# A change to a kernel

A Trainium2 kernel in Tile. Each change is traced through the code before it is run; then its result is given, and at the end why.

## The inputs

From the reference program:

~~~python
D_MODEL = 2048
BATCH = 1
SEQ = 256
DEPTH = 1
DEC_BATCH = 8
DEC_SEQ = 8
PAST_LEN = 2048
PAGE_SIZE = 128
D_MIX = D_MODEL
D_A = D_MIX // 2
A_HEADS = 8
A_EXPAND = 128
A_VDIM = D_A // A_HEADS
FORGET_DIM = A_HEADS * A_EXPAND
C_CONV = D_MIX - D_A
CONV_W = 31
CHUNK = 64
D_FF = 5632
MEM_LEN = 256
XA_HEADS = 4
XA_HDIM = 128
XA_DIM = XA_HEADS * XA_HDIM
D_IN = 2 * FORGET_DIM + 2 * D_A + 2 * C_CONV
EPS = 1e-6
FFN_RES = 0.5
kernel_name = 'hymba_hgrn2_conformer_macaron_step'
_drawn_inputs = setup_inputs
def setup_inputs(seed: int = 0) -> dict:
    key = jax.random.key(seed)
    ks = iter(jax.random.split(key, 48))
    def nrm(shape, scale):
        return scale * jax.random.normal(next(ks), shape, jnp.float32)
    def gain(shape):
        return 1.0 + nrm(shape, 0.05)
    return {
        'x_prompt': nrm((BATCH, SEQ, D_MODEL), 1.0),
        'x_sample': nrm((DEC_BATCH, DEC_SEQ, D_MODEL), 1.0),
        'mem_prompt': nrm((BATCH, MEM_LEN, D_MODEL), 1.0),
        'state_hgrn': nrm((DEPTH, DEC_BATCH, A_HEADS, A_EXPAND, A_VDIM), 0.1),
        'state_conv': nrm((DEPTH, DEC_BATCH, CONV_W - 1, C_CONV), 0.5),
        'cache_mem_k': nrm((DEPTH, DEC_BATCH, MEM_LEN, XA_HEADS, XA_HDIM), 1.0),
        'cache_mem_v': nrm((DEPTH, DEC_BATCH, MEM_LEN, XA_HEADS, XA_HDIM), 1.0),
        'norm_ffn1': gain((DEPTH, D_MODEL)),
        'ffn1_w_gate': nrm((DEPTH, D_MODEL, D_FF), D_MODEL ** -0.5),
        'ffn1_w_up': nrm((DEPTH, D_MODEL, D_FF), D_MODEL ** -0.5),
        'ffn1_w_down': nrm((DEPTH, D_FF, D_MODEL), D_FF ** -0.5),
        'norm_mix': gain((DEPTH, D_MODEL)),
        'w_in': nrm((DEPTH, D_MODEL, D_IN), D_MODEL ** -0.5),
        'hgrn_lb': nrm((DEPTH + 1, FORGET_DIM), 0.5),
        'hgrn_gnorm': gain((DEPTH, A_VDIM)),
        'conv_w': nrm((DEPTH, CONV_W, C_CONV), CONV_W ** -0.5),
        'conv_b': nrm((DEPTH, C_CONV), 0.02),
        'conv_ln_g': gain((DEPTH, C_CONV)),
        'conv_ln_b': nrm((DEPTH, C_CONV), 0.02),
        'w_out': nrm((DEPTH, D_MIX, D_MODEL), D_MIX ** -0.5),
        'norm_xattn': gain((DEPTH, D_MODEL)),
        'norm_mem': gain((DEPTH, D_MODEL)),
        'xattn_wq': nrm((DEPTH, D_MODEL, XA_DIM), D_MODEL ** -0.5),
        'xattn_wk': nrm((DEPTH, D_MODEL, XA_DIM), D_MODEL ** -0.5),
        'xattn_wv': nrm((DEPTH, D_MODEL, XA_DIM), D_MODEL ** -0.5),
        'xattn_wo': nrm((DEPTH, XA_DIM, D_MODEL), XA_DIM ** -0.5),
        'norm_ffn2': gain((DEPTH, D_MODEL)),
        'ffn2_w_gate': nrm((DEPTH, D_MODEL, D_FF), D_MODEL ** -0.5),
        'ffn2_w_up': nrm((DEPTH, D_MODEL, D_FF), D_MODEL ** -0.5),
        'ffn2_w_down': nrm((DEPTH, D_FF, D_MODEL), D_FF ** -0.5),
        'norm_final': gain((D_MODEL,)),
    }
def setup_inputs(seed=0):
    import zlib
    import numpy as np
    out = dict(_drawn_inputs(seed))
    spreads = {}
    factors = {'hgrn_gnorm': 3.158,
     'conv_b': 3.677,
     'conv_ln_b': 7.799,
     'norm_xattn': 8.0,
     'norm_ffn2': 3.359}
    for name, (base, spread) in spreads.items():
        noise = np.random.default_rng([zlib.crc32(name.encode()), seed]).standard_normal(out[name].shape)
        drawn = base * np.exp(spread * noise) if base else spread * noise
        out[name] = __import__('jax').numpy.asarray(drawn.astype(out[name].dtype))
    for name, factor in factors.items():
        out[name] = (out[name] * factor).astype(out[name].dtype)
    return out
~~~

## The kernel

This version passes the check below. Parts that the changes do not touch are left out, as marked.

~~~python
import contextlib
import dataclasses
import numpy as np
import concourse.bacc as bacc
import concourse.bass as bass
import concourse.tile as tile
from concourse import bass_utils, mybir
F32 = mybir.dt.float32
F32R = mybir.dt.float32r
U8 = mybir.dt.uint8
AF = mybir.ActivationFunctionType
ALU = mybir.AluOpType
AX = mybir.AxisListType
P = 128
DM = 2048
KT = DM // P
FF = 5632
FT = FF // P
NP = 256
NS = 64
T = NP + NS
NSEQ = 8
TS = 8
NH = 8
NC = 8
TAPS = 31
PAD = TAPS - 1
USEQ = PAD + TS
UW = PAD + NP + NSEQ * USEQ
XH = 4
MEM = 256
XCUTS = ((0, 1), (1, 2), (2, 4), (4, 6), (6, 8), (8, 12), (12, 16))
HEAD = 5
EPS = 1e-6
PARTS = [8, 8, 8, 8, 8, 4]
LEVELS = [(0, T), (1, T), (2, T), (4, T), (8, NP), (16, NP), (32, NP), (64, NP)]
V_NORM = {"ffn1": 0, "mix": 16, "xattn": 32, "mem": 48, "ffn2": 64, "final": 80}
V_LB = 96
V_GN = 112
V_CB = 113
V_LG = 121
V_LBIAS = 129
V_CW = 137
V_TOT = V_CW + TAPS * NC
G_TOT = 2 * 3 * FT + 8 + 48 + 16 + 4 + 4
CRATE = 1.5
HRATE = 1.2
OUTPARTS = [list(range(7)), list(range(8, 16)) + [7]]
def out_order():
    for part, tiles in enumerate(OUTPARTS):
        behind = 0 if part else 4
        order = [(n, kt) for n in range(behind) for kt in tiles[:-1]] + [(n, tiles[-1]) for n in range(behind)]
        order += [(n, kt) for n in range(behind, KT) for kt in tiles]
        for n, kt in order:
            yield n, kt, kt == tiles[0], kt == tiles[-1], part
def mixer_order():
    convs = [("c", i) for i in range(NC)]
    heads = [("h", i) for i in range(NH)]
    return convs[:1] + [p for pair in zip(convs[1:], heads) for p in pair] + heads[-1:]
def restride(ap, offset, dims):
    base = ap.ap
    return dataclasses.replace(ap, offset=ap.offset + offset, ap=[list(base[0])] + [list(d) for d in dims])
def hymba(tc, A, O):
    nc = tc.nc
    count = [0]
    def tl(pool, shape, dt, tag, bufs):
        count[0] += 1
        return pool.tile(shape, dt, tag=tag, name=f"{tag}_{count[0]}", bufs=bufs)
    def after(ins, first):
        tc.add_manual_dep(
            ins.ins,
            first.ins.name,
            mybir.DependencyInfo(mybir.DependencyClass.NoSync, mybir.DependencyReason.DATA),
            reason="accumulation",
        )
    with (
        tc.tile_pool(name="const", bufs=1) as cp,
        tc.tile_pool(name="main", bufs=1) as mp,
        tc.tile_pool(name="psum", bufs=1, space=bass.MemoryType.PSUM) as pp,
    ):
        def phase(name):
            return tc.tile_pool(name=name, bufs=1, reuse_waits="tile")
        def acc():
            return tl(pp, [P, 512], F32, "acc", 4)
        def sm():
            return tl(pp, [P, 512], F32, "sm", 4)
        vec = cp.tile([P, V_TOT], F32, name="vec")
        x0 = cp.tile([P, KT + T], F32, name="x0")
        xparts = [x0[:, KT:].unsqueeze(1)]
        for k0, k1 in XCUTS[1:]:
            xparts.append(cp.tile([P, k1 - k0, T], F32, name=f"x{k0}"))
        xs = [xp[:, k - k0, :] for (k0, k1), xp in zip(XCUTS, xparts) for k in range(k0, k1)]
        ones = cp.tile([P, P], F32, name="ones")
        ident = cp.tile([P, P], F32, name="ident")
        eps = cp.tile([P, 1], F32, name="eps")
        msk = cp.tile([P, len(LEVELS), T], U8, name="msk")
        vmask = cp.tile([P, 2], F32, name="vmask")
        sel = cp.tile([P, NS], F32, name="sel")
        at = [cp.tile([P, T], F32, name=f"at{i}") for i in range(2)]
        lb = cp.tile([P, NH], F32, name="lb")
        oml = cp.tile([P, NH], F32, name="oml")
        noml = cp.tile([P, NH], F32, name="noml")
        kT = cp.tile([P, XH, MEM], F32, name="kT")
        vM = cp.tile([P, 2, 512], F32, name="vM")
        rmem = []
        def norm(name, k):
            c = V_NORM[name] + k
            return vec[:, c : c + 1]
        def split(hi, lo, src):
            nc.scalar.copy(hi, src)
            nc.vector.tensor_tensor(lo, src, hi.bitcast(F32), ALU.subtract)
        def pair(tag, w=T):
            return (tl(mp, [P, w], F32R, tag + "h", 16), tl(mp, [P, w], F32R, tag + "l", 17 if tag == "h" else 16))
        fetched = [0]
        units = []
        upos = [0]
        ahead = [4]
        def load(cuts=(0, 1024), queue=nc.sync):
            raw = tl(mp, [P, 1024], F32, "raw", 3)
            g, u = divmod(fetched[0], 2)
            for a, b in zip(cuts, cuts[1:]):
                (nc.sync if a else queue).dma_start(raw[:, a:b], A["w"][g, :, u * 1024 + a : u * 1024 + b])
            fetched[0] += 1
            return raw
        def halves():
            units.append((tl(mp, [P, 1024], F32R, "whi", 4), tl(mp, [P, 1024], F32R, "wlo", 4)))
            return units[-1]
        early = []
        def fetch():
            with tc.high_priority():
                raw = early.pop(0) if early else load()
                split(*halves(), raw)
        def unit():
            while len(units) < 2 * G_TOT and len(units) < upos[0] + ahead[0]:
                fetch()
            u = units[upos[0]]
            units[upos[0]] = None
            upos[0] += 1
            return u
        queues = []
        def pump():
            for q in queues:
                q["due"] = q.get("due", 0) + q["rate"]
                while q["due"] >= 1:
                    q["due"] -= 1
                    while q["jobs"]:
                        try:
                            with tc.high_priority() if q.get("first") else contextlib.nullcontext():
                                next(q["jobs"][0])
                            break
                        except StopIteration:
                            q["jobs"].pop(0)
        def drain():
            while any(q["jobs"] for q in queues):
                pump()
            queues.clear()
        mms = [0]
        pace = [4]
        def tick(n):
            mms[0] += n
            if mms[0] >= pace[0]:
                mms[0] -= pace[0]
                pump()
        def mm3(out, w, kk, xh, xl, first, last):
            hi = w[0][:, kk * P : (kk + 1) * P]
            lo = w[1][:, kk * P : (kk + 1) * P]
            nc.tensor.matmul(out, hi, xh, start=first, stop=False)
            nc.tensor.matmul(out, hi, xl, start=False, stop=False)
            nc.tensor.matmul(out, lo, xh, start=False, stop=last)
            tick(1)
        def strip(xg, ps, between=None):
            for half in range(2):
                if half and between is not None:
                    between()
                w = unit()
                for kk in range(8):
                    k = half * 8 + kk
                    mm3(ps, w, kk, *xg[k], k == 0, k == KT - 1)
        def root(r, ps, n):
            v = tl(mp, [P, r.shape[-1]], F32, "sq", 2)
            a = sm()[:, : r.shape[-1]]
            nc.scalar.activation(r, ps, AF.Sqrt, bias=eps, scale=1.0 / n)
            nc.scalar.activation(v, ps, AF.Identity, bias=eps, scale=1.0 / n)
            nc.vector.reciprocal(r, r)
            nc.scalar.activation(a, r, AF.Square)
            nc.vector.scalar_tensor_tensor(a, v, -0.5, a, ALU.mult, ALU.mult)
            nc.vector.scalar_tensor_tensor(r, a, 1.5, r, ALU.add, ALU.mult)
        class Stat:
            def __init__(self, tail=False):
                self.n = 0
                self.tail = tail
            def add(self, x):
                if self.n == 0:
                    self.total = tl(mp, [P, T], F32, "ssq", 1)
                    nc.scalar.activation(self.total, x, AF.Square)
                else:
                    s = tl(mp, [P, T], F32, "sq", 2)
                    nc.scalar.activation(s, x, AF.Square)
                    if self.n < KT - 1 or not self.tail:
                        nc.vector.tensor_tensor(self.total, self.total, s, ALU.add)
                    else:
                        self.last = s
                self.n += 1
            def rstd(self):
                ps = sm()
                nc.tensor.matmul(ps[:, :T], ones, self.total, start=True, stop=not self.tail)
                if self.tail:
                    nc.tensor.matmul(ps[:, :T], ones, self.last, start=False, stop=True)
                r = tl(mp, [P, T], F32, "r", 1)
                root(r, ps[:, :T], DM)
                return r
        def scaled_split(k, name, gain=None):
            h, l = pair("xg")
            gain = norm(name, k) if gain is None else gain
            nc.scalar.activation(h, xs[k], AF.Copy, scale=gain)
            nc.vector.scalar_tensor_tensor(l, xs[k], gain, h.bitcast(F32), ALU.mult, ALU.subtract)
            return h, l
        def ffn(pool, xg, done, head, setup=None, close=None):
            def gate(pg, r):
                t = tl(pool, [P, T], F32, "fa", 2)
                nc.vector.tensor_tensor(t, pg[:, :T], r, ALU.mult)
                nc.scalar.activation(t, t, AF.Silu)
                nc.vector.tensor_tensor(t, t, r, ALU.mult)
                return t
            def up(pu, t):
                hp = pair("h")
                h = tl(pool, [P, T], F32, "fb", 2)
                nc.vector.tensor_tensor(h, pu[:, :T], t, ALU.mult)
                split(*hp, h)
                return hp
            for pi, np_ in enumerate(PARTS):
                last_part = pi == len(PARTS) - 1
                hs = []
                if pi == 0:
                    r, strips_ = head(xg)
                    for pg, pu in strips_:
                        t = gate(pg, r)
                        if pu is None:
                            pu = acc()
                            strip(xg, pu[:, :T])
                        hs.append(up(pu, t))
                while len(hs) < np_:
                    if last_part and close is not None:
                        close(len(hs))
                    pg = acc()
                    strip(xg, pg[:, :T])
                    t = gate(pg, r)
                    pu = acc()
                    strip(xg, pu[:, :T])
                    hs.append(up(pu, t))
                w = None
                if last_part and close is not None:
                    close(np_)
                late = []
                for n in range(KT):
# ... lines 256 to 258 left out
                    if last_part and n < 2:
                        late.append(ps)
                        for kk in range(np_ - 1):
                            mm3(ps[:, :T], w, n * np_ + kk, *hs[kk], kk == 0, False)
                        if n == 0:
                            continue
                        for m, ps in enumerate(late):
                            mm3(ps[:, :T], w, m * np_ + np_ - 1, *hs[np_ - 1], False, True)
                            nc.vector.scalar_tensor_tensor(xs[m], ps[:, :T], 0.5, xs[m], ALU.mult, ALU.add)
                            done(m)
                        continue
                    for kk in range(np_):
                        mm3(ps[:, :T], w, n * np_ % 8 + kk, *hs[kk], kk == 0, kk == np_ - 1)
                    nc.vector.scalar_tensor_tensor(xs[n], ps[:, :T], 0.5, xs[n], ALU.mult, ALU.add)
                    if last_part:
                        done(n)
                if pi == 0 and setup is not None:
                    setup(pool)
        def first_strips(xg):
            with tc.manual_schedule():
                nc.gpsimd.memset(ones, 1.0)
                nc.gpsimd.memset(eps, EPS)
                warm = sm()
                for _ in range(7):
                    nc.tensor.matmul(warm[:, :P], ones, ones, start=True, stop=True)
                table = cp.tile([P, 1], F32, name="table")
                nc.scalar.copy(table, eps)
                nc.sync.dma_start(x0, A["x"][:, : KT + T])
                def load_x(i, queue):
                    k0, k1 = XCUTS[i]
                    queue.dma_start(xparts[i].rearrange("p a b -> p (a b)"), A["x"][:, KT + k0 * T : KT + k1 * T])
                nblocks = KT * HEAD
                raws = [load((0, 256, 512, 1024), nc.scalar)]
                load_x(1, nc.sync)
                raws.append(load())
                load_x(2, nc.sync)
                raws.append(load())
                parts = list(range(3, len(XCUTS)))
                sq = []
                def x_tile(k):
                    if k:
                        xg.append(scaled_split(k, "ffn1", x0[:, k : k + 1]))
                    else:
                        h, l = pair("xg")
                        gain = x0[:, :1]
                        nc.vector.tensor_scalar(h, xs[0], gain, None, ALU.mult)
                        nc.vector.scalar_tensor_tensor(l, xs[0], gain, h.bitcast(F32), ALU.mult, ALU.subtract)
                        xg.append((h, l))
                def square(k):
                    if k == 0:
                        sq.append(tl(mp, [P, T], F32, "ssq", 1))
                        nc.scalar.activation(sq[0], xs[0], AF.Square)
                    else:
                        q = tl(mp, [P, T], F32, "sq", 2)
                        nc.scalar.activation(q, xs[k], AF.Square)
                        nc.vector.tensor_tensor(sq[0], sq[0], q, ALU.add)
                def cast(u, a, b):
                    if a == 0:
                        halves()
                    hi, lo = units[u]
                    split(hi[:, a:b], lo[:, a:b], raws[u][:, a:b])
                    if b == 1024:
                        if fetched[0] < nblocks // 8 + 4:
                            raws.append(load())
                        if parts:
                            load_x(parts.pop(0), nc.sync)
                        if len(raws) == 8:
                            nc.sync.dma_start(vec, A["vec"])
                work = []
# ... lines 328 to 332 left out
                for u in range(nblocks // 8 + 2):
                    step = 256 if u == 0 else 512 if u == 1 else 1024
                    for a in range(0, 1024, step):
                        work.append((u * 8 + a // P, 1, cast, (u, a, a + step)))
                work.sort(key=lambda z: z[:2])
                ps = [sm() for _ in range(2)] + [acc() for _ in range(HEAD - 2)]
                for i in range(nblocks):
                    while work and work[0][0] <= i + 8:
# ... lines 341 to 348 left out
                while work:
                    _, _, f, args = work.pop(0)
                    f(*args)
                early.extend(raws[len(units) :])
                tot = sm()
                nc.tensor.matmul(tot[:, :T], ones, sq[0], start=True, stop=True)
                r = tl(mp, [P, T], F32, "r", 1)
                root(r, tot[:, :T], DM)
            tc.no_sync_barrier()
            ps.append(None)
            return r, list(zip(ps[::2], ps[1::2]))
        mems = []
        def setup(fp):
            nc.sync.dma_start(ident, A["ident"])
            nc.sync.dma_start(vmask, A["vmask"])
            nc.sync.dma_start(sel, A["sel"])
            for i0 in range(0, len(LEVELS), 3):
                i1 = min(i0 + 3, len(LEVELS))
                t = tl(fp, [P, 3, T], F32, "t4k", 2)
                nc.sync.dma_start(t[:, : i1 - i0], A["msk"][:, i0:i1, :])
# ... lines 369 to 373 left out
            lmax = cp.tile([P, NH], F32, name="lmax")
            le0 = cp.tile([P, NH], F32, name="le0")
            le1 = cp.tile([P, NH], F32, name="le1")
            nc.vector.tensor_tensor(lmax, l0, l1, ALU.max)
            nc.vector.tensor_tensor(le0, l0, lmax, ALU.subtract)
            nc.vector.tensor_tensor(le1, l1, lmax, ALU.subtract)
            nc.scalar.activation(le0, le0, AF.Exp)
            nc.scalar.activation(le1, le1, AF.Exp)
            nc.vector.tensor_tensor(le1, le0, le1, ALU.add)
            nc.vector.reciprocal(le1, le1)
            nc.vector.tensor_tensor(lb, le0, le1, ALU.mult)
            nc.vector.tensor_scalar(oml, lb, -1.0, 1.0, ALU.mult, ALU.add)
            nc.vector.tensor_scalar(noml, lb, 1.0, None, ALU.subtract)
            mtot = tl(fp, [P, 1024], F32, "mtot", 1)
            for g in range(4):
                m = fp.tile([P, 4, MEM], F32, name=f"mem{g}")
                mems.append(m)
                flat = m.rearrange("p a b -> p (a b)")
                nc.sync.dma_start(flat, A["mem"][:, g, :])
                if g == 0:
                    nc.scalar.activation(mtot, flat, AF.Square)
                else:
                    s = tl(fp, [P, 1024], F32, "t4k", 2)
                    nc.scalar.activation(s, flat, AF.Square)
                    nc.vector.tensor_tensor(mtot, mtot, s, ALU.add)
            nc.vector.tensor_tensor(mtot[:, :512], mtot[:, :512], mtot[:, 512:], ALU.add)
            nc.vector.tensor_tensor(mtot[:, :MEM], mtot[:, :MEM], mtot[:, MEM:512], ALU.add)
            ps = sm()
            nc.tensor.matmul(ps[:, :MEM], ones, mtot[:, :MEM], start=True, stop=True)
            rmem.append(fp.tile([P, MEM], F32, name="rmem"))
            root(rmem[0], ps[:, :MEM], DM)
        with phase("ffn1") as fp:
            stat1 = Stat(True)
            mpairs = []
            def mem_tiles(n):
                for k in range(len(mpairs), n):
                    mx = mems[k // 4][:, k % 4, :]
                    nc.vector.scalar_tensor_tensor(mx, mx, norm("mem", k), rmem[0], ALU.mult, ALU.mult)
                    mpairs.append(pair("h", MEM))
                    split(*mpairs[k], mx)
            order = contextlib.ExitStack()
            def close(n):
                if n == PARTS[-1]:
                    order.enter_context(tc.manual_schedule(engines={mybir.EngineType.PE}))
                else:
                    mem_tiles(3 * n)
            ffn(fp, [], lambda n: stat1.add(xs[n]), first_strips, setup, close)
            mem_tiles(KT)
            pv = [acc() for _ in range(4)]
            xg = []
            for k in range(KT):
                mh, ml = mpairs[k]
                w = unit()
                for mt in range(2):
                    a = slice(mt * P, (mt + 1) * P)
                    for i in range(2):
                        b = slice(i * 512, i * 512 + 512)
                        ps = pv[2 * i + mt]
                        nc.tensor.matmul(ps, mh[:, a], w[0][:, b], start=k == 0, stop=False)
                        nc.tensor.matmul(ps, mh[:, a], w[1][:, b], start=False, stop=False)
                        nc.tensor.matmul(ps, ml[:, a], w[0][:, b], start=False, stop=k == KT - 1)
                if k == 2:
                    r = stat1.rstd()
                    for n in range(KT):
                        t = tl(fp, [P, T], F32, "gt", 2)
                        nc.vector.scalar_tensor_tensor(t, xs[n], norm("mix", n), r, ALU.mult, ALU.mult)
                        hp = pair("xg")
                        split(*hp, t)
                        xg.append(hp)
            for mt in range(2):
                nc.scalar.copy(vM[:, mt, :], pv[mt])
            nc.sync.dma_start(O["mv"], vM)
            kM = tl(fp, [P, 2, 512], F32, "t4k", 2)
            for mt in range(2):
                nc.scalar.copy(kM[:, mt, :], pv[2 + mt])
            nc.sync.dma_start(O["mk"], kM)
            order.close()
        with phase("mixer") as wk:
            def tmp(tag, bufs=2, w=T):
                return tl(wk, [P, w], F32, tag, bufs)
            ones_r = wk.tile([P, P], F32R, name="ones_r")
            nc.scalar.copy(ones_r, ones)
            qpad = wk.tile([P, NSEQ, 32], F32, name="qpad")
            nc.gpsimd.memset(qpad, 0.0)
            qks = wk.tile([P, 2, P], F32, name="qks")
            nc.gpsimd.memset(qks, 0.0)
            kpad = qks[:, 1, :]
            vpad = wk.tile([P, P], F32, name="vpad")
            nc.gpsimd.memset(vpad, 0.0)
            dws = [None] * NC
            csum = []
            oc = [None] * KT
            def keys():
                for h in range(XH):
                    ps = sm()
                    for mt in range(2):
                        s = slice(mt * P, (mt + 1) * P)
                        nc.tensor.transpose(ps[:, s], kM[:, mt, h * P : (h + 1) * P], ident)
                    nc.scalar.copy(kT[:, h, :], ps[:, :MEM])
            def conv_in(c):
                u = tl(wk, [P, UW], F32, "u", 3)
                nc.gpsimd.memset(u[:, :PAD], 0.0)
                nc.sync.dma_start(u[:, PAD + NP :], A["conv"][c])
                pa, pb = acc(), acc()
                strip(xg, pa[:, :T])
                if c == 0:
                    keys()
                strip(xg, pb[:, :T])
                us = u[:, PAD + NP :].rearrange("p (s j) -> p s j", j=USEQ)
# ... lines 483 to 491 left out
                nc.sync.dma_start(O["conv"][c], u[:, NP:])
                return u, us
            def conv_taps(c, u, us):
                dw = tl(mp, [P, T], F32, "hl", 17)
                ds = dw[:, NP:].rearrange("p (s j) -> p s j", j=TS)
                cb = vec[:, V_CB + c : V_CB + c + 1]
                c0 = V_CW + c * TAPS
                wide = restride(vec[:, c0 : c0 + TAPS], 0, [[0, 2], [0, TS], [1, TAPS]])
                for j in range(TAPS):
                    cw = vec[:, c0 + j : c0 + j + 1]
                    if j == 0:
                        nc.vector.tensor_scalar(dw[:, :NP], u[:, :NP], cw, cb, ALU.mult, ALU.add)
                    else:
                        nc.vector.scalar_tensor_tensor(dw[:, :NP], u[:, j : j + NP], cw, dw[:, :NP], ALU.mult, ALU.add)
                    if j % 8 == 7 or j == TAPS - 1:
                        g = j // 8
                        pr = tl(wk, [P, 2, TS, TAPS], F32, "taps", 1)
                        win = restride(us[:, 2 * g : 2 * g + 2, :], 0, [[USEQ, 2], [1, TS], [1, TAPS]])
                        nc.vector.tensor_tensor(pr, win, wide, ALU.mult)
# ... lines 511 to 515 left out
                if c == 0:
                    csum.append(tmp("csum", 1))
                    nc.scalar.copy(csum[0], dw)
                else:
                    nc.vector.tensor_tensor(csum[0], csum[0], dw, ALU.add)
            def conv_norm():
                ps = sm()
                nc.tensor.matmul(ps[:, :T], ones, csum[0], start=True, stop=True)
                mu = tmp("mu", 1)
                nc.scalar.mul(mu, ps[:, :T], 1.0 / (NC * P))
                vs = tmp("csum", 1)
                yield
                for c in range(NC):
                    nc.vector.tensor_tensor(dws[c], dws[c], mu, ALU.subtract)
                    if c == 0:
                        nc.scalar.activation(vs, dws[c], AF.Square)
                    else:
                        s = tl(mp, [P, T], F32, "sq", 2)
                        nc.scalar.activation(s, dws[c], AF.Square)
                        nc.vector.tensor_tensor(vs, vs, s, ALU.add)
                    yield
                for _ in range(7):
                    yield
                ps = sm()
                nc.tensor.matmul(ps[:, :T], ones, vs, start=True, stop=True)
                rs = tmp("mu", 1)
                root(rs, ps[:, :T], NC * P)
                yield
                for c in range(NC):
# ... lines 545 to 552 left out
                    oc[NH + c] = pair("h")
                    split(*oc[NH + c], dws[c])
                    yield
            def head_in(h):
                s0 = tl(wk, [P, NSEQ, P], F32, "t4", 3)
                nc.sync.dma_start(s0, A["s0"][h])
                pf = acc()
                strip(xg, pf[:, :T])
                f = tmp("f")
                nc.scalar.activation(f, pf[:, :T], AF.Sigmoid)
                qk = tl(wk, [P, 2 * T], F32, "qk", 2)
                q, k = qk[:, :T], qk[:, T:]
                nc.scalar.activation(k, f, AF.Identity, bias=oml[:, h : h + 1], scale=noml[:, h : h + 1])
# ... lines 566 to 573 left out
                vT = tmp("vT")
                nc.scalar.copy(vT[:, :P], pi[:, :P])
                nc.scalar.copy(vT[:, P:NP], restride(pi, NP - 1, [[-1, P]]))
                nc.scalar.copy(vT[:, NP:], pi[:, NP:T])
                late["v"] = vT
                pg = acc()
# ... lines 580 to 582 left out
                late["g"] = gt
            def spread(dst, src):
                nc.scalar.copy(restride(dst, 0, [[16, NSEQ], [1, TS]]), restride(src, 0, [[TS, NSEQ], [1, TS]]))
            def level_of(H):
                if H == 2:
                    return 8, [[16, NSEQ], [2, 2], [1, 2]], [[TS, NSEQ], [4, 2], [1, 2]]
                return (0 if H == 4 else 12), [[16, NSEQ], [1, 4]], [[TS, NSEQ], [1 if H == 4 else 2, 4]]
            def backwards(src, tag):
                out = tl(wk, [P, P], F32, tag, 1)
                nc.scalar.copy(out, restride(src, NP - 1, [[-1, P]]))
                return out
            def to_tokens(srcs, tag, bufs):
                ps = sm()
                n = len(srcs)
                for b, src in enumerate(srcs):
                    nc.tensor.transpose(ps[:, b * P : (b + 1) * P], src, ident)
                out = tl(wk, [P, n, P], F32, tag, bufs)
                nc.scalar.copy(out.rearrange("p a b -> p (a b)"), ps[:, : n * P])
                return out
            def head(h, s0, f, qk, late):
                q, k = qk[:, :T], qk[:, T:]
# ... lines 604 to 612 left out
                for i, (H, w) in enumerate(LEVELS):
# ... lines 614 to 617 left out
                    else:
# ... lines 619 to 625 left out
                        if w == T:
                            to, cols, toks = level_of(H)
                            nc.scalar.copy(restride(qks[:, 0, :], to, cols), restride(q, NP + H, toks))
                            nc.scalar.copy(restride(kpad, to, cols), restride(k, NP, toks))
                        if H == 8:
                            nc.tensor.matmul(g[:, P:NP], kpad, qks[:, 0, :], start=True, stop=True)
                    if H == 0:
                        nc.vector.tensor_tensor(q, q, f, ALU.mult)
                    else:
                        nb = w // (2 * H)
                        dst = restride(qk, H, [[T - H, 2], [2 * H, nb], [1, H]])
# ... lines 637 to 644 left out
                    if H == 0:
                        nc.vector.copy_predicated(a, msk[:, i, :], g[:, :T])
                    else:
                        nc.vector.copy_predicated(
                            *(restride(z, H, [[2 * H, P // H], [1, H]]) for z in (a, msk[:, i, :])),
# ... lines 650 to 659 left out
                f128 = foff - NP // P
                nc.scalar.copy(
                    restride(qpad.rearrange("p a b -> p (a b)"), 0, [[64, 4], [40, 2], [1, TS]]),
                    restride(q, NP, [[2 * TS, 4], [TS, 2], [1, TS]]),
# ... lines 664 to 669 left out
                for H in (1, 2):
                    to, cols, toks = level_of(H)
                    nc.scalar.copy(restride(vpad, to, cols), restride(v, NP, toks))
                vt = to_tokens((v[:, :P], v[:, P:NP], vpad), "vt", 2)
                vm = tl(wk, [P, 2, P], F32, "vm", 1)
                def masked():
                    for i in range(2):
                        nc.scalar.activation(vm[:, i, :], vt[:, 2, :], AF.Copy, scale=vmask[:, i : i + 1])
                def scaled():
                    for i in range(NSEQ):
                        nc.scalar.activation(s0[:, i, :], s0[:, i, :], AF.Copy, scale=fall[:, f8 + i : f8 + i + 1])
                if h < NH - 1:
                    masked()
                yield
                px = sm()
                for i2 in range(2):
                    for c in range(4):
# ... lines 687 to 695 left out
                        )
                xi = tl(wk, [P, P], F32, "xi", 1)
                nc.scalar.copy(xi, px[:, :P])
                yield
                if h == NH - 1:
                    yield
                po = sm()
                first = nc.tensor.matmul(po[:, :P], vt[:, 0, :], a[:, :P], start=True, stop=False, skip_group_check=True)
                def more(*args):
                    after(nc.tensor.matmul(*args, start=False, stop=True, skip_group_check=True), first)
                more(po[:, P:NP], vt[:, 1, :], a[:, P:NP])
                more(po[:, NP:T], vt[:, 2, :], a[:, NP:])
                more(po[:, NP:T], xi, sel)
                yield
                if h < NH - 1:
                    scaled()
                pu = sm()
                st = tl(wk, [P, 2, P], F32, "st", 1)
                for b in range(2):
                    nc.tensor.matmul(pu[:, b * P : (b + 1) * P], ket[:, b, :], vt[:, b, :], start=True, stop=True)
                yield
                nc.vector.tensor_copy(st[:, 0, :], pu[:, :P])
# ... lines 718 to 728 left out
                nc.scalar.activation(o2, po[:, :T], AF.Square)
                pn = [sm()[:, : 2 * P], sm()[:, : 2 * P], sm()[:, : 2 * P], acc()[:, : 2 * P]]
                for c in range(4):
                    rows = slice(32 * c, 32 * c + 32)
                    nc.tensor.matmul(
                        pn[c],
                        ket[rows, 2, :],
                        vm[rows].rearrange("p a b -> p (a b)"),
                        start=True,
                        stop=True,
                        tile_position=(32 * c, 0),
                    )
# ... lines 741 to 744 left out
                yield
                oh, ol = tl(wk, [P, T], F32R, "oh", 1), tl(wk, [P, T], F32R, "ol", 1)
                split(oh, ol, o2)
                yield
                ps = sm()
                nc.tensor.matmul(ps[:, :T], ones_r, oh, start=True, stop=False)
                nc.tensor.matmul(ps[:, :T], ones_r, ol, start=False, stop=True)
                root(o2, ps[:, :T], P)
                yield
                nc.vector.tensor_tensor(o2, po[:, :T], o2, ALU.mult)
                nc.vector.scalar_tensor_tensor(o2, o2, vec[:, V_GN : V_GN + 1], late["g"], ALU.mult, ALU.mult)
                oc[h] = pair("h")
                split(*oc[h], o2)
            hq = {"rate": HRATE, "jobs": []}
            cq = {"rate": CRATE, "jobs": []}
            queues.extend([hq, cq])
            for kind, i in mixer_order():
                if kind == "c":
                    cq["jobs"].append(conv_taps(i, *conv_in(i)))
                    if i == NC - 1:
                        cq["jobs"].append(conv_norm())
                else:
                    head_in(i)
            while len(hq["jobs"]) > 1:
                pump()
            order = contextlib.ExitStack()
            order.enter_context(tc.manual_schedule(engines={mybir.EngineType.PE}))
            hq["first"] = True
            stat = Stat(True)
            xg = []
            open_ = {}
            for i, (n, kt, first, last, part) in enumerate(out_order()):
                if part and queues:
                    drain()
                    order.close()
                if i % 8 == 0:
                    w = unit()
                if first:
                    open_[n] = acc()
                mm3(open_[n][:, :T], w, i % 8, *oc[kt], first, last)
                if last:
                    nc.vector.tensor_tensor(xs[n], open_.pop(n)[:, :T], xs[n], ALU.add)
                    if part:
                        xg.append(scaled_split(n, "xattn"))
                        stat.add(xs[n])
        with phase("xattn") as ap:
            scale = float(128.0**-0.5)
            roots = []
            qs = []
            qms = []
            os_ = []
            pm = ap.tile([P, 1024], F32, name="pm")
            nc.gpsimd.memset(pm, 0.0)
            for h in range(XH):
                qm = ap.tile([P, NSEQ, 32], F32, name=f"qm{h}")
                nc.gpsimd.memset(qm, 0.0)
                qms.append(qm)
            kv = {}
            def load_kv(name, j):
                for g in range(4):
                    t = tl(ap, [P, 1024], F32, "kv", 8)
                    nc.sync.dma_start(t, A[name][j, g])
                    kv[name, j, g] = t
            def exps(ps, out, n, sums):
                mx = tl(ap, [P, n], F32, f"mx{n}", 2)
                nc.vector.tensor_reduce(mx, ps, AX.X, ALU.max)
                nc.vector.tensor_scalar(mx, mx, -scale, None, ALU.mult)
                for j in range(n):
                    nc.scalar.activation(
                        out[:, j, :], ps[:, j, :], AF.Exp, bias=mx[:, j : j + 1], scale=scale, accum_out=sums[:, j : j + 1]
                    )
                nc.vector.reciprocal(sums, sums)
            def qstrip(h):
                ps = acc()
                strip(xg, ps[:, :T], (lambda: roots.append(stat.rstd())) if h == 0 else None)
                q = tl(ap, [P, T], F32, "q", XH)
                nc.vector.tensor_tensor(q, ps[:, :T], roots[0], ALU.mult)
                nc.gpsimd.tensor_copy(
                    restride(qms[h].rearrange("p a b -> p (a b)"), 0, [[128, 2], [40, 4], [1, TS]]),
                    restride(q, NP, [[32, 2], [TS, 4], [1, TS]]),
                )
                qs.append(q)
                os_.append(pair("h"))
            def attend(h):
                for _ in range(5 if h == 0 else 2):
                    yield
                ps = sm()
                for j in range(2):
                    nc.tensor.matmul(
                        ps[:, j * 256 : (j + 1) * 256], qs[h][:, j * P : (j + 1) * P], kT[:, h, :], start=True, stop=True
                    )
                pr = tl(ap, [P, 2, MEM], F32, "pr", 2)
                sums = tl(ap, [P, 2], F32, "sums", 2)
                exps(ps.rearrange("p (a b) -> p a b", a=2), pr, 2, sums)
# ... lines 839 to 841 left out
                yield
                pt = sm()
                for mc in range(2):
                    for j in range(2):
# ... lines 846 to 848 left out
                pT = tl(ap, [P, 2, NP], F32, "pT", 2)
                nc.scalar.copy(pT.rearrange("p a b -> p (a b)"), pt)
                yield
                po = sm()
                for mc in range(2):
                    nc.tensor.matmul(
                        po[:, :NP], vM[:, mc, h * P : (h + 1) * P], pT[:, mc, :], start=mc == 0, stop=mc == 1
                    )
                split(os_[h][0][:, :NP], os_[h][1][:, :NP], po[:, :NP])
            def attend_sample(j):
                yield
                yield
                ps = sm()
                for i4 in range(4):
                    for c in range(4):
                        h, i = 2 * j + c // 2, (c % 2) * 4 + i4
                        nc.tensor.matmul(
                            ps[c * 32 : (c + 1) * 32, :MEM],
                            qms[h][:, i, :],
                            kv["ck", j, i // 2][:, ((i % 2) * 2 + c // 2) * MEM : ((i % 2) * 2 + c // 2 + 1) * MEM],
                            start=i4 == 0,
                            stop=i4 == 3,
                            tile_position=(0, c * 32),
                        )
                pr = tl(ap, [P, 1, MEM], F32, "prs", 2)
                sums = tl(ap, [P, 1], F32, "sums1", 2)
                exps(ps[:, :MEM].unsqueeze(1), pr, 1, sums)
                yield
                yield
                pt = sm()
                for mc in range(2):
                    nc.tensor.transpose(pt[:, mc * P : (mc + 1) * P], pr[:, 0, mc * P : (mc + 1) * P], ident)
# ... lines 881 to 883 left out
                yield
                po = sm()
                for mc in range(2):
                    for i4 in range(4):
# ... lines 888 to 901 left out
                yield
                pt = sm()
                nc.tensor.transpose(pt[:, :P], on, ident)
                for c in range(2):
                    h = 2 * j + c
                    split(os_[h][0][:, NP:], os_[h][1][:, NP:], pt[:, c * 64 : (c + 1) * 64])
            aq = {"rate": 1, "jobs": []}
            sq = {"rate": 1, "jobs": []}
            queues.extend([aq, sq])
            pace[0] = 2
            load_kv("ck", 0)
# ... lines 913 to 915 left out
            for h in range(XH):
                qstrip(h)
                aq["jobs"].append(attend(h))
                if h % 2:
                    sq["jobs"].append(attend_sample(h // 2))
            drain()
            xg = []
# ... lines 923 to 930 left out
        with phase("ffn2") as fp:
            stat, stat1 = Stat(), Stat(True)
            def head(xg):
                pg, pu = acc(), acc()
                strip(xg, pg[:, :T])
                for k in range(KT):
                    stat.add(xs[k])
                strip(xg, pu[:, :T])
                return stat.rstd(), [(pg, pu)]
            def last(n):
                stat1.add(xs[n])
                if n < KT - 1:
                    nc.scalar.activation(xs[n], xs[n], AF.Copy, scale=norm("final", n))
                if n == 1:
                    warm = cp.tile([P, 1], F32, name="warm")
                    nc.scalar.activation(warm, stat1.total[:, :1], AF.Sqrt)
# ... lines 947 to 986 left out
def strips(w):
    k, n = w.shape
    a = w.reshape(k // P, P, n // P, P).transpose(2, 1, 0, 3)
    return a.reshape(n // P, P, k)
def downs(w):
    out = []
    f0 = 0
    for np_ in PARTS:
        a = w[f0 * P : (f0 + np_) * P].reshape(np_, P, KT, P).transpose(2, 1, 0, 3)
        g = 16 // np_
        a = a.reshape(KT // g, g, P, np_ * P).transpose(0, 2, 1, 3)
        out.append(a.reshape(KT // g, P, 2048))
        f0 += np_
    return out
# ... lines 1001 to 1017 left out
    kv = np.concatenate([f["xattn_wv"][0], f["xattn_wk"][0]], axis=1)
# ... lines 1019 to 1036 left out
    def cols(v):
        return v.reshape(-1, P).T
# ... lines 1039 to 1091 left out
OUTS = {
# ... lines 1093 to 1099 left out
def kernel(**inputs):
    arrays = {"in_" + k: v for k, v in pack(inputs).items()}
    nc = bacc.Bacc("TRN2", target_bir_lowering=False, num_devices=1, dynamic_dma_scratch_size=1024)
    A = {
        k[3:]: nc.dram_tensor(k, v.shape, mybir.dt.from_np(v.dtype), kind="ExternalInput").ap()
        for k, v in arrays.items()
    }
    O = {k: nc.dram_tensor("out_" + k, s, F32, kind="ExternalOutput").ap() for k, s in OUTS.items()}
# ... lines 1108 to 1125 left out
~~~

## The check

Each version is built for the chip and then run in the instruction-level simulator with its race detector on. The run must end, and the outputs must be finite and agree with the reference within bounds. A version can fail by a data race, a semaphore race, a deadlock, NaN or inf, wrong values, a read of memory that it has not written, or a refusal by the build. The simulator fills memory that was never written with NaN and refuses most reads of bytes that still belong to an earlier tile. Tile gives a tile its slot at its first write; tiles of one tag take their slots in the order in which the code first writes them, while other ready work may be reordered; a deadlock over slots is found when the kernel is built.

## Change 1, to the kernel above

~~~diff
--- before.py
+++ after.py
@@ -91,6 +91,7 @@
             xparts.append(cp.tile([P, k1 - k0, T], F32, name=f"x{k0}"))
         xs = [xp[:, k - k0, :] for (k0, k1), xp in zip(XCUTS, xparts) for k in range(k0, k1)]
         ones = cp.tile([P, P], F32, name="ones")
+        ones_r = cp.tile([P, P], F32R, name="ones_r")
         ident = cp.tile([P, P], F32, name="ident")
         eps = cp.tile([P, 1], F32, name="eps")
         msk = cp.tile([P, len(LEVELS), T], U8, name="msk")
@@ -185,6 +186,16 @@
             nc.scalar.activation(a, r, AF.Square)
             nc.vector.scalar_tensor_tensor(a, v, -0.5, a, ALU.mult, ALU.mult)
             nc.vector.scalar_tensor_tensor(r, a, 1.5, r, ALU.add, ALU.mult)
+        def total_of(*srcs):
+            ps = sm()[:, : srcs[0].shape[-1]]
+            hs = []
+            for src in srcs:
+                two = [tl(mp, [P, src.shape[-1]], F32R, "sq", 2) for _ in range(2)]
+                split(*two, src)
+                hs += two
+            for i, z in enumerate(hs):
+                nc.tensor.matmul(ps, ones_r, z, start=i == 0, stop=i == len(hs) - 1)
+            return ps
         class Stat:
             def __init__(self, tail=False):
                 self.n = 0
@@ -202,12 +213,9 @@
                         self.last = s
                 self.n += 1
             def rstd(self):
-                ps = sm()
-                nc.tensor.matmul(ps[:, :T], ones, self.total, start=True, stop=not self.tail)
-                if self.tail:
-                    nc.tensor.matmul(ps[:, :T], ones, self.last, start=False, stop=True)
+                ps = total_of(self.total, *([self.last] if self.tail else []))
                 r = tl(mp, [P, T], F32, "r", 1)
-                root(r, ps[:, :T], DM)
+                root(r, ps, DM)
                 return r
         def scaled_split(k, name, gain=None):
             h, l = pair("xg")
@@ -283,6 +291,7 @@
                     nc.tensor.matmul(warm[:, :P], ones, ones, start=True, stop=True)
                 table = cp.tile([P, 1], F32, name="table")
                 nc.scalar.copy(table, eps)
+                nc.scalar.copy(ones_r, ones)
                 nc.sync.dma_start(x0, A["x"][:, : KT + T])
                 def load_x(i, queue):
                     k0, k1 = XCUTS[i]
@@ -398,12 +407,11 @@
                     nc.vector.tensor_tensor(mtot, mtot, s, ALU.add)
             nc.vector.tensor_tensor(mtot[:, :512], mtot[:, :512], mtot[:, 512:], ALU.add)
             nc.vector.tensor_tensor(mtot[:, :MEM], mtot[:, :MEM], mtot[:, MEM:512], ALU.add)
-            ps = sm()
-            nc.tensor.matmul(ps[:, :MEM], ones, mtot[:, :MEM], start=True, stop=True)
+            ps = total_of(mtot[:, :MEM])
             rmem.append(fp.tile([P, MEM], F32, name="rmem"))
-            root(rmem[0], ps[:, :MEM], DM)
+            root(rmem[0], ps, DM)
         with phase("ffn1") as fp:
-            stat1 = Stat(True)
+            stat1 = Stat()
             mpairs = []
             def mem_tiles(n):
                 for k in range(len(mpairs), n):
@@ -451,8 +459,6 @@
         with phase("mixer") as wk:
             def tmp(tag, bufs=2, w=T):
                 return tl(wk, [P, w], F32, tag, bufs)
-            ones_r = wk.tile([P, P], F32R, name="ones_r")
-            nc.scalar.copy(ones_r, ones)
             qpad = wk.tile([P, NSEQ, 32], F32, name="qpad")
             nc.gpsimd.memset(qpad, 0.0)
             qks = wk.tile([P, 2, P], F32, name="qks")
~~~

### Trace

1. Hunks, in order.
 - Hunk 1 adds `ones_r`, [P, P] F32R, to the pool `const` (512 bytes per partition).
 - Hunk 2 adds `total_of`. It takes one `sm()` bank, and for each source two [P, w] F32R tiles of tag "sq" (2 slots). It calls `split` on them and runs matmuls against `ones_r`.
 - Hunk 3 makes `Stat.rstd` use `total_of(self.total, self.last)` when `tail` is set, otherwise `total_of(self.total)`.
 - Hunk 4 writes `ones_r` inside `first_strips`.
 - Hunk 5 makes `setup` use `total_of(mtot[:, :MEM])`.
 - Hunk 6 changes the ffn1 `stat1` from `Stat(True)` to `Stat()`.
 - Hunk 7 removes the mixer's `ones_r` and its copy.

2. `ones_r`: who writes it before the first read? `nc.gpsimd.memset(ones, 1.0)` comes first, and then `nc.scalar.copy(ones_r, ones)` inside the manual schedule. The copy is cross-engine from GpSimd to ScalarE, and the dependency on `ones` is tracked. The first reader is `total_of` in `setup`, which runs after part 0 of the FFN. The mixer's `nc.tensor.matmul(ps[:, :T], ones_r, oh, ...)` now finds the outer name, which holds the same values. Its neighbours on ScalarE are `copy(table, eps)` before and the part 0 work after, and neither touches `ones_r`. This point is sound.

3. Operand legality. `split(hi, lo, src)` does `nc.scalar.copy(hi, src)` and then `tensor_tensor(lo, src, hi.bitcast(F32), subtract)`. Both outputs are F32R in SBUF. The matmul then takes F32R stationary [128, 128] and F32R moving [128, 320] or [128, 256], with at most 512 output columns in one bank. This is the same form as the `ones_r` with `oh`, `ol` pair. Start is set on the first matmul only and stop on the last only, so one group owns one bank. The sum hi + lo keeps the value. Operands and group flags are legal.

4. PSUM slots. `ps = sm()[:, :w]`, and `root` takes another `sm()` for `a`. Two of four "sm" slots are used, as before. `root(r, ps, DM)` receives a view of width T or MEM, and `r.shape[-1]` matches it. Nothing changes in bank pressure.

5. `setup`, one source of width 256. Earlier "sq" tiles come from `first_strips`: `square` for k = 1..15, and `v` in `root`. All their readers are earlier in the code, so both slots free. hi takes one slot and lo the other. The matmuls on hi and lo then release them. `v` in `root` is the third "sq" tile; it is first written by `nc.scalar.activation(v, ps, ...)`, which reads the finished `ps`, so hi and lo are already read by then. It needs one slot and gets it. No cycle arises here.

6. ffn1 `stat1 = Stat()`. For n = 1..15 each `s` is squared and added to `self.total`; n = 0 writes `total` itself. With `tail` False, the condition `self.n < KT - 1 or not self.tail` is true at n = 15, so `last` is never set and all 16 squares reach `total`. `rstd` then calls `total_of(self.total)`: two tiles in two slots, with s15 freed by its add. The PE order is fixed by `manual_schedule` there, but the `total_of` matmuls stand after the V/K matmuls of k = 0..2 and wait only on ScalarE and VectorE work. `s` tiles are in turn freed by VectorE adds and do not need the PE. This use closes too.

7. Are other `Stat(True)` objects left? Yes: the mixer has `stat = Stat(True)`, and ffn2 has `stat, stat1 = Stat(), Stat(True)`. The mixer one is filled by `stat.add(xs[n])` under `if last: ... if part:`. `OUTPARTS[1]` closes each n = 0..15 once, so add runs 16 times. Its consumer is `qstrip(0)`, whose `between` calls `roots.append(stat.rstd())`.

8. Slots of "sq" for that stat, A and B. Each of the 15 tiles s1..s15 is written by a Square.
 - s1 in A: its add frees A.
 - A middle trip, s8: written once s6 is released, then added.
 - s14 in, say, A: its add frees A.
 - s15 in B: at `self.n` = 15 with `tail` True the code does `self.last = s` and no add. B stays held until the readers of `last` have run.

 No other "sq" allocation is printed between this and `rstd`. The queue was drained at the first entry of part 1, so `conv_norm` and `head` are past.

9. `total_of(self.total, self.last)` with those slots. The first trip creates hi0 and lo0 and splits `total`: `copy(hi0, total)` takes A, and `tensor_tensor(lo0, total, hi0...)` needs a slot. B holds `last`. Could A be freed for lo0? No, since the subtraction that writes lo0 reads hi0 itself, so hi0 must be live in A. So lo0 needs B, and B frees only after the readers of `last`.

10. Who reads `last`? Only the second trip: `copy(hi1, last)` and `tensor_tensor(lo1, last, hi1...)`. hi1 is a later tile of the same tag, first written after lo0. It waits for lo0 to have its slot, and then for one of hi0 or lo0 to be released by its matmul. Therefore lo0 waits for the release of `last`, `last` waits for hi1 and lo1, and these wait for lo0. The cycle is closed on every schedule.

11. Could a different order rescue it? Suppose the `last` split went first: hi1 in A, and lo1 needs a second slot while its operand `last` sits in B and its operand hi1 in A. Three live tiles are needed in two slots, so that order also fails. The old code held only `last` and read it directly in a matmul, so no extra "sq" tile was needed while `last` lived. In the new code the ffn1 stat avoids this by becoming `Stat()`, but the mixer stat does not.

12. Space, since the new tile now lives in `const` for the whole kernel. `const` comes to about 36.9 KB in decimal bytes:
 - `vec` 1540, `x0` 1344, other x parts 19200, `ones` and `ident` 1024
 - `msk` 2560, `at` 2560, `kT` and `vM` 8192
 - `sel`, `lb` and small ones under 500.

 `main`: "xg" 40960, "h" 33 · 1280 = 42240, "raw" 12288, "whi"/"wlo" 32768, "sq" 2560, "ssq" 1280 and "r" 1280, which is 133376. The large printed `xattn` tiles: "kv" 32768, `pm` 4096, `qm` 4096, "q" 5120, "pr" 4096, "prs" 2048, "pT" 4096, so 56320. The sum is near 226.6 KB, and 512 is added, against 229376 minus the 1024 scratch. Some xattn tiles stand in left-out lines, so the total cannot be formed. A refusal for space is possible but is not shown by the printed lines. The mixer total is unchanged, because the tile only moved there.

13. ffn2's `stat1` is also `Stat(True)`; its consumer is in left-out lines, so it is not counted on.

14. Weighing. The data paths, the PSUM groups and the early uses hold. The tail use through `qstrip(0)` needs hi0, lo0 and `last` live together in two "sq" slots, on any schedule. The forecast is that the build finds a slot deadlock at the first query strip's `rstd`. A refusal for space by the 512 bytes ranks second.

Verdict before the run: it deadlocks (chance of passing: 3 in 100).

### Result

The version deadlocked.

~~~text
DeadlockException: Deadlock detected!
Tile kv_2361_15605 (needed by I-15606, InstDMACopy from kernel.py::812) is waiting for a slot of tag 'kv' of pool 'xattn' (bufs=8); all of that tag's slots are held by kv_2353_15589, kv_2354_15591, kv_2355_15593, kv_2356_15595, kv_2357_15597, kv_2358_15599, kv_2359_15601, kv_2360_15603.
Tile sq_2375_15654 (needed by I-15656, InstTensorTensor from kernel.py::112) is waiting for a slot of tag 'sq' of pool 'main' (bufs=2); all of that tag's slots are held by sq_2352_15573, sq_2374_15653.
Tile whi_2471_16189 (needed by I-16191, InstTensorCopy from kernel.py::111) is waiting for a slot of tag 'whi' of pool 'main' (bufs=4); all of that tag's slots are held by whi_2417_15870, whi_2431_15963, whi_2438_16006, whi_2462_16147.
Tile raw_2497_16313 (needed by I-16314, InstDMACopy from kernel.py::123) is waiting for a slot of tag 'raw' of pool 'main' (bufs=3); all of that tag's slots are held by raw_2470_16187, raw_2479_16229, raw_2488_16271.
If the tiles on a line above must be live at the same time, raise bufs= for their tag or give some of them another tag.
  line 1114, in kernel: with tile.TileContext(nc) as tc:
~~~

## Trying a fix

Steps 8 to 10 found it: sq_2352 is `last`, sq_2374 is hi0, and sq_2375 is lo0, the output of the subtraction I-15656, with bufs=2. The repair must release `last` before the split of `total`, inside `rstd`, which covers any tailed caller.

~~~diff
--- before.py
+++ after.py
@@ -214,5 +214,7 @@
                 self.n += 1
             def rstd(self):
-                ps = total_of(self.total, *([self.last] if self.tail else []))
+                if self.tail:
+                    nc.vector.tensor_tensor(self.total, self.total, self.last, ALU.add)
+                ps = total_of(self.total)
                 r = tl(mp, [P, T], F32, "r", 1)
                 root(r, ps, DM)
~~~

The add is the only reader of `last`, so its "sq" slot is free before lo0 needs one; hi0 and lo0 then fill both slots, and `v` follows their matmuls. No tile is added, and the sum is the same up to rounding. A tailed `stat1` in ffn2 is covered if the left-out lines call `rstd`. What remains is a fault in those lines, or the 512 bytes of `ones_r` in `const`; both seem unlikely. Chance of passing: 88 in 100.

The patched version passed the check.

The run confirms that with `last` folded into `total` before the split, the build and check pass; it was not run on a chip. The patch cures the fault and keeps `total_of`, giving up the tail's separate matmul: the split now waits for the fifteenth add, the one that takes in the sixteenth square. The try's "must" is too strict: a third "sq" slot would also break this cycle, if the space allowed it, since hi1 could then follow hi0's matmul and `last` would be read. No printed caller passes two sources any more. Whether ffn2's tailed `stat1` reaches `rstd` rests on left-out lines, as the try said.

## Why change 1 failed

By the check's text a tile gets its slot at its first write, and the tiles of one tag are first written in code order. Tile releases the slot only after all accesses to the tile. Before the change `rstd` read `last` directly in a matmul, so it needed no further "sq" tile while `last` was held. After the change lo0 waits for the slot of `last`, and `last` is released only by its own split, whose tiles come after lo0 in the same tag.

On a chip. The build stops while the instructions are being ordered, so no program exists and nothing reaches a chip.

The trace in hindsight. The forecast was right, and steps 8 to 10 decided it.

Step 1 is false in its count: "Hunk 7 removes the mixer's `ones_r`". The diff prints six hunks; the `Stat()` edit called "Hunk 6" is part of the fifth, and the removal is the sixth.

Step 12 rested partly on left-out xattn lines, and step 14 ranked a space refusal second. The patched version keeps the same 512 bytes in `const` and passes, so that doubt is settled. Step 13 left ffn2's `stat1`, also `Stat(True)`, open because its consumer is left out; the patched version keeps it tailed and passes, with the fold in `rstd` for any call that comes through there.

To carry over. When a helper starts taking its scratch tiles from a tag that its own inputs may occupy, count the input still held plus every tile live at once against `bufs`, and do this for each caller, including each object built with the option that holds a tile back.
